# A change to a kernel

A Trainium2 kernel in raw Bass. Each change is traced through the code before it is run; then its result is given, and at the end why.

## The inputs

From the reference program:

~~~python
D_MODEL = 1024
BATCH = 1
SEQ = 1024
DEPTH = 1
CHUNK = 64
HEAD_DIM = 64
SB_HEADS = D_MODEL // 4 // HEAD_DIM
SB_WIDTH = SB_HEADS * HEAD_DIM
SB_BLOCK = 128
LRU_WIDTH = D_MODEL // 2
LRU_BLOCKS = 8
LRU_BLOCK_DIM = LRU_WIDTH // LRU_BLOCKS
LRU_C = 8.0
CONV_WIDTH = 4
SWA_HEADS = D_MODEL // 4 // HEAD_DIM
SWA_KV_HEADS = 2
SWA_GROUP = SWA_HEADS // SWA_KV_HEADS
SWA_WIDTH = SWA_HEADS * HEAD_DIM
SWA_KV_WIDTH = SWA_KV_HEADS * HEAD_DIM
WINDOW = 128
WINDOW_CHUNKS = WINDOW // CHUNK
REL_BUCKETS = 32
REL_MAX_DIST = 128
D_MIX = SB_WIDTH + LRU_WIDTH + SWA_WIDTH
D_IN = 3 * SB_WIDTH + 2 * LRU_WIDTH + SWA_WIDTH + 2 * SWA_KV_WIDTH
D_FF = 4 * D_MODEL
EPS = 1e-6
NEG_INF = -1e30
kernel_name = "hymba_style_sb_rglru_swa_encoder"
_drawn_inputs = setup_inputs
def setup_inputs(seed: int = 0) -> dict:
    key = jax.random.key(seed)
    ks = jax.random.split(key, 20)
    f32 = jnp.float32
    L = DEPTH
    def nrm(k, shape, scale):
        return jax.random.normal(k, shape, f32) * scale
    def gain(k, shape):
        return 1.0 + 0.05 * jax.random.normal(k, shape, f32)
    a0 = jax.random.uniform(ks[10], (L, LRU_WIDTH), f32, 0.9, 0.999)
    return {
        "x": jax.random.normal(ks[0], (BATCH, SEQ, D_MODEL), f32),
        "g_pre_mix": gain(ks[1], (L, D_MODEL)),
        "w_in": nrm(ks[2], (L, D_MODEL, D_IN), D_MODEL ** -0.5),
        "conv_w": nrm(ks[3], (L, CONV_WIDTH, LRU_WIDTH), CONV_WIDTH ** -0.5),
        "conv_b": nrm(ks[4], (L, LRU_WIDTH), 0.01),
        "lru_wa": nrm(ks[5], (L, LRU_BLOCKS, LRU_BLOCK_DIM, LRU_BLOCK_DIM), LRU_BLOCK_DIM ** -0.5),
        "lru_ba": nrm(ks[6], (L, LRU_WIDTH), 0.01),
        "lru_wx": nrm(ks[7], (L, LRU_BLOCKS, LRU_BLOCK_DIM, LRU_BLOCK_DIM), LRU_BLOCK_DIM ** -0.5),
        "lru_bx": nrm(ks[8], (L, LRU_WIDTH), 0.01),
        "lru_lambda": jnp.log(a0) - jnp.log1p(-a0),
        "swa_sinks": nrm(ks[9], (L, SWA_HEADS), 0.5),
        "rel_bias": nrm(ks[11], (REL_BUCKETS, SWA_HEADS), 0.5),
        "g_group": gain(ks[12], (L, D_MIX)),
        "w_out": nrm(ks[13], (L, D_MIX, D_MODEL), D_MIX ** -0.5),
        "g_post_mix": gain(ks[14], (L, D_MODEL)),
        "g_pre_mlp": gain(ks[15], (L, D_MODEL)),
        "w_ff_in": nrm(ks[16], (L, D_MODEL, D_FF), D_MODEL ** -0.5),
        "w_ff_out": nrm(ks[17], (L, D_FF, D_MODEL), D_FF ** -0.5),
        "g_post_mlp": gain(ks[18], (L, D_MODEL)),
    }
def setup_inputs(seed=0):
    import zlib
    import numpy as np
    out = dict(_drawn_inputs(seed))
    spreads = {}
    factors = {'lru_ba': 41.591, 'lru_bx': 29.392, 'swa_sinks': 200.0}
    for name, (base, spread) in spreads.items():
        noise = np.random.default_rng([zlib.crc32(name.encode()), seed]).standard_normal(out[name].shape)
        drawn = base * np.exp(spread * noise) if base else spread * noise
        out[name] = __import__('jax').numpy.asarray(drawn.astype(out[name].dtype))
    for name, factor in factors.items():
        out[name] = (out[name] * factor).astype(out[name].dtype)
    return out
~~~

## The kernel

This version passes the check below. Parts that the changes do not touch are left out, as marked.

~~~python
import math
from contextlib import ExitStack
import numpy as np
import concourse.bass as bass
from concourse import mybir
F32 = mybir.dt.float32
F32R = mybir.dt.float32r
U32 = mybir.dt.uint32
ALU = mybir.AluOpType
ACT = mybir.ActivationFunctionType
AX_X = mybir.AxisListType.X
P = 128
BANK = 512
S = 1024
# ... lines 15 to 27 left out
TOK = S // P
# ... lines 29 to 31 left out
IN_COLS = [768, 1024, 1280, 1536, 0, 256, 1792, 2048, 512]
N_IN = len(IN_COLS)
# ... lines 34 to 41 left out
A_SLOTS, B_SLOTS = 3, 4
# ... lines 43 to 54 left out
def encoder_layer(nc, x, w_in, lru_wa, lru_wx, swa_sinks, rel_bias, w_out, g_post_mix, w_ff_in,
# ... lines 56 to 58 left out
    with ExitStack() as ctx:
        K = 1024
        base = (nc.sbuf_base + 31) // 32 * 32
        ACT_AT, W_AT, STAGE_AT, Y_AT, X_AT, WORK_AT, CONST_AT = (
# ... lines 63 to 94 left out
        b_op = at("b_op", [P, B_SLOTS, 2, 2, BANK], W_AT + 8 * K, F32R)
        a_op = at("a_op", [P, A_SLOTS, 2, 2, BANK], ACT_AT, F32R)
# ... lines 97 to 148 left out
        ps = ctx.enter_context(nc.psum_tensor("ps", [P, 8, BANK], F32))
# ... lines 150 to 196 left out
        y_ready, y_added = sem("y_ready"), sem("y_added")
# ... lines 198 to 203 left out
        a_hi_ready, a_lo_ready, b_hi_ready, b_lo_ready = (
            sem("a_hi_ready"), sem("a_lo_ready"), sem("b_hi_ready"), sem("b_lo_ready"))
# ... lines 206 to 223 left out
                return xr[:, 8 + n, :]
            return y[:, 2 * min(g - 4, 2) + n, :]
        sq_t = [y[:, 0, :], y[:, 1, :]]
        sk_t = [y[:, 2, :], y[:, 3, :]]
        sv_t = [y[:, 4, :], y[:, 5, :]]
        cq_t = y[:, 6:8, :].rearrange("p i n -> p (i n)")
        ck_t, cv_t = xr[:, 8, :], xr[:, 9, :]
        o_t = [work[:, 0, :], work[:, 1, :], *[xr[:, 4 + c, :] for c in range(LRU_TILES)],
               work[:, 2, :], work[:, 3, :]]
        def w_slot(t, slot, kind):
            v = t[:, slot, :]
            return (v.rearrange("p (k n) -> p k n", k=KD) if kind == "in"
                    else v.rearrange("p (k n) -> p k n", k=OUT_K))
        MIX_SETS = ((0, 1), (2, 3), (4, 5), (6, 7))
        N_ROOTS = 1 + len(MIX_SETS)
        BY_TENSOR = {0: 0, 1: 2, 2: 4}
        FINAL = (3, 4, 5, 6, 7)
        GAINED = ((0, 0), (1, 0), (2, 0), (3, 0), (4, 1), (5, 1), (0, 1), (1, 1), (2, 1), (3, 1),
                  (6, 1), (7, 1), (4, 0), (5, 0), (6, 0), (7, 0))
        def gains_of(i):
            return 1 + max(GAINED.index((i, c)) for c in range(2))
        def gained_rows(i):
            return y_gained[(0, 1, 0, 2)[i // 2]][:, i % 2, :]
        def h_rows(i):
            return y[:, i, :] if i < 6 else gained_rows(i)
        DVE_TURNS = (5, 7, 9, 11)
        def turned_bank(t):
            return t if t < 4 else 4 + t % 4
        def turns_off(eng, t):
            by_dve = sum(u <= t for u in DVE_TURNS)
            eng.wait_ge(ut_by_act, t + 1 - by_dve)
            if by_dve:
                eng.wait_ge(ut_by_dve, by_dve)
        def turn_off(eng, t):
            by_dve = sum(u <= t for u in DVE_TURNS)
            if t in DVE_TURNS:
# ... lines 260 to 267 stand in the diff
        ROUNDED = (1, 2, 3, 0)
        Y0 = 6 * TOK
        CONV_AFTER = tuple(8 + 6 * c for c in range(LRU_TILES))
        GATES_AFTER = tuple(f + 2 for f in CONV_AFTER)
        INPUT_AFTER = tuple(f + 3 for f in CONV_AFTER)
        SCAN_AFTER = tuple(f + 4 for f in CONV_AFTER)
        def banks_out(n):
            return TOK * (n if n <= 2 else 2 * n - 2)
        def tile_copied(g, n):
            return 4 * g + 3 + n
        def slot_free(eng, g):
            if 2 <= g < N_IN + 2:
                eng.wait_ge(proj_ready, 4 * (g - 1))
            elif g >= N_IN + 2:
                eng.wait_ge(y_ready, banks_out(g - 1 - N_IN))
        UNITS = [(p, t) for p, ts in ((0, (7, 6, 5, 4, 0, 1, 2, 3)), (1, (4, 5, 6, 7, 3, 2, 1, 0)))
                 for t in ts]
        HEADS = 2 * len(UNITS)
        CHAIN = 4
        LEAD = 3
        def keys(n):
            return P * (UNITS[n // 2][1] + 1)
        def pieces(n):
            return -(-keys(n) // BANK)
        def win_piece(h, c=0):
            return 2 * h + c
        def piece(n, c=0):
            return 8 + sum(pieces(m) for m in range(n)) + c
        def piece_bank(i):
            return 4 + (i if i < 4 else i % 2)
        def turned_slot(i):
            return wt_slots[i % 3]
        WINDOW_ROWS = 2
        FILL_UNITS = (0, 1, 2, 3, 6, 7, 8, 9, 10, 11, 12, 13)
        N_EARLY = WINDOW_ROWS + len(FILL_UNITS)
        SUM_UNIT, SPREAD_UNIT = 4, 8
# ... lines 304 to 312 left out
        LAST_BANKS = 4 * ((N_PRODUCTS - 1) % 2)
# ... lines 314 to 353 left out
        def _(sp):
            def half_granule(dst, src, piece, slot):
                if not (isinstance(piece, int) and piece < 2):
                    sp.wait_ge(w_lo_ready, piece - 1)
                sp.dma_start(dst, src).then_inc(stage_loaded[slot], 16)
# ... lines 359 to 416 left out
            for m, w in enumerate((lru_wa, lru_wx)):
# ... lines 418 to 421 left out
            for g in range(3, N_IN):
                load_in(g, w_in[0], IN_COLS[g])
            for n in range(2):
                load_out(N_IN + n, w_out[0], (2 * P, 4 * P), 512 * n)
            load_out_by_group(N_IN + 2, w_out[0], 0)
            load_out_by_group(N_IN + 3, w_out[0], 512)
# ... lines 428 to 449 left out
            sp.wait_ge(y_ready, 2 * TOK)
            sp.dma_start(wq21[:, :, :], block_of(0, 1, 0)).then_inc(wq_loaded[2], 16)
            for i in range(TOK):
                if i == 4:
                    sp.dma_start(wq12[:, :, :], block_of(0, 0, 1)).then_inc(wq_loaded[1], 16)
                if i == 6:
                    sp.wait_ge(y_ready, Y0)
# ... lines 457 to 484 left out
        def _(pool):
# ... lines 486 to 511 left out
            def sum_squares(grp, tiles):
                pool.wait_ge(grp_sq, sum(len(x) for x in GROUPS[:grp + 1]))
# ... lines 514 to 538 left out
            pool.wait_ge(w_lo_ready, 2 * (N_IN + N_OUT))
# ... lines 540 to 546 left out
        def _(pe):
# ... lines 548 to 588 left out
            def token_major(slot, a_hi, a_lo, s, ks, bank, first=0, last=OUT_K - 1):
                whi, wlo = w_slot(w_hi, slot, "out"), w_slot(w_lo, slot, "out")
# ... lines 591 to 615 left out
            def group_sums(grp, bank, squares):
                pe.wait_ge(sq_summed, grp + 1)
# ... lines 618 to 622 left out
            def square_turns(grp, squares):
                pe.wait_ge(sq_summed, grp + 1)
                for i in range(TOK):
                    mm = nc.tensor.transpose(ps[:, SQUARE_BANKS[grp][i // 4], P * (i % 4):P * (i % 4 + 1)],
# ... lines 627 to 658 left out
            for g in range(1, N_IN):
                pe.wait_ge(w_lo_ready, 2 * (g + 1))
                for half in range(HALVES):
                    for n in range(2):
# ... lines 663 to 669 left out
                        if f == 4 * N_IN - 1:
# ... lines 671 to 685 left out
                        if f == 4 * N_IN - 4:
                            window_scores(0)
                        if f == 4 * N_IN - 3:
                            pe.wait_ge(proj_copied, 4 * N_IN - 3)
# ... lines 690 to 736 left out
            def scores(u):
                p, t = UNITS[u]
                if u == 0:
                    pe.wait_ge(proj_copied, 4 * N_IN)
# ... lines 741 to 777 left out
            def recurrent_out(n, ks=range(OUT_K)):
                g, s = divmod(n, TOK)
                if s == 0 and ks[0] == 0:
                    pe.wait_ge(w_lo_ready, 2 * (N_IN + g + 1))
# ... lines 782 to 792 left out
                mm = token_major((N_IN + g) % 2, f_hi, f_lo, s, ks, bank_out(n))
                if ks[-1] == OUT_K - 1:
                    mm.then_inc(y_ready, 1)
# ... lines 796 to 820 left out
                if u in FILL_UNITS:
                    recurrent_out(row_of(u), range(2, OUT_K))
                if u == SUM_UNIT:
                    square_turns(1, win_sq[:, 0, :])
            recurrent_out(N_EARLY, range(1))
            weighted(len(UNITS) - 1)
            recurrent_out(N_EARLY, range(1, OUT_K))
            for n in range(N_EARLY + 1, 2 * TOK):
                recurrent_out(n)
            def turn_hidden_inputs(ts):
                for t in ts:
                    half, k = divmod(t, KD)
                    pe.wait_ge(hn_ready, 4 * (half + 1))
                    if t < 4:
                        pe.wait_ge(grp_var, 3)
                    elif t < 8:
                        pe.wait_ge(y_added, added_to(Y0))
                    else:
                        turn_off(pe, t - 4)
                    for i in range(4):
                        mm = nc.tensor.transpose(ps[:, turned_bank(t), P * i:P * (i + 1)],
                                                 h_rows(4 * half + i)[:, P * k:P * (k + 1)],
                                                 ident[:, :])
                    mm.then_inc(xt_ready, 1)
            for e, (s, g) in enumerate(OUT_ORDER):
                n = 2 * TOK + 2 * e
                if e == 0:
                    pe.wait_ge(o_copied, 4)
                if s == 0:
                    pe.wait_ge(w_lo_ready, 2 * (N_IN + g + 1))
                for i, k in enumerate((2, 0)):
                    pe.wait_ge(mix_lo, 6 + 2 * i)
                    if n + i >= N_EARLY + 4:
                        pe.wait_ge(y_added, added_to(n + i - 3))
                    token_major((N_IN + g) % 2, act_hi, act_lo, s, (k, k + 1), bank_out(n + i),
# ... lines 856 to 866 stand in the diff
                                    (stat[:, 0, k, cols], stat[:, 1, k, cols]),
                                    (mov[:, 0, k, :], mov[:, 1, k, :]),
                                    fresh and kk == 0 and k == 0, kk == 1 and k == 1, True)
            TURNS_AT = ({4: (4,), 5: (5,), 6: (6,), 7: (7,)},
                        {2: (8,), 3: (9,), 4: (10,), 5: (11,), 6: (12,), 7: (13,)})
            def product(s, i):
                n = PRODUCTS * s + i
                last = n == N_PRODUCTS - 1
                for kk in range(2):
                    pe.wait_ge(a_lo_ready, 2 * n + kk + 1)
                    pe.wait_ge(b_lo_ready, 2 * n + kk + 1)
                    if kk == 0 and n >= 2:
                        if act_reads(n - 1):
                            pe.wait_ge(act_evicted, act_reads(n - 1))
                        if dve_reads(n - 1):
                            pe.wait_ge(dve_evicted, dve_reads(n - 1))
                    if last:
                        continue
                    for k in range(2):
                        for t in range(4):
                            if n == 0:
                                turn_hidden_inputs(TURNS_AT[kk].get(4 * k + t, ()))
                                if kk == 0 and k == 0:
                                    turn_off(pe, t)
                            elif n == 1 and kk == 0 and k == 0:
                                turn_off(pe, 2 * KD - 4 + t)
                            mm = half_product(s, n, kk, k, t, i in FRESH)
                            if kk == 1 and k == 1 and t % 2:
                                mm.then_inc(product_done, 1)
                    if kk == 0:
                        mm.then_inc(half_done, 1)
                if last:
                    for t in range(4):
                        for kk in range(2):
                            for k in range(2):
# ... lines 902 to 918 left out
        def _(act):
# ... lines 920 to 924 left out
            def round_weights(s, slot):
                nc.scalar.copy(w_hi[:, slot, 1024 * s:1024 * (s + 1)], stage[:, s, :])\
                    .then_inc(w_hi_ready, 1)
            def split_hi(g, slot):
                slot_free(act, g)
                for s in range(2):
                    if s and g >= N_IN + 2:
                        act.wait_ge(window_w_loaded, 32 * (g - N_IN - 1))
                    else:
                        act.wait_ge(stage_loaded[s], 16 * (g + 1))
                    round_weights(s, slot)
# ... lines 936 to 951 left out
            def spread_copy():
                act.wait_ge(rs_spread, 1)
                for half in range(2):
                    ins = nc.scalar.copy(rs_row[:, BANK * half:BANK * (half + 1)],
                                         ps[:, 5 + 2 * half, :])
                ins.then_inc(rs_row_ready, 1)
            def group_rsqrt(grp):
                cols = slice(TOK * grp, TOK * (grp + 1))
                act.wait_ge(grp_var, grp + 1)
                after(nc.scalar.activation(ln_var[:, cols], var[:, cols], ACT.Ln))
                nc.scalar.activation(rs0[:, cols], ln_var[:, cols], ACT.Exp, scale=-0.5)\
                    .then_inc(grp_rs0, 1)
# ... lines 964 to 970 left out
            def round_quarter(q):
                s, odd = divmod(q, 2)
                act.wait_ge(stage_loaded[s] if odd else quarter_loaded[s], 16)
                nc.scalar.copy(w_hi[:, 0, BANK * q:BANK * (q + 1)],
# ... lines 975 to 987 left out
            nc.scalar.copy(rel_row, ps[0:4, 4, 0:REL_SPAN + 1]).then_inc(rel_copied, 1)
# ... lines 989 to 1034 left out
            for g in range(N_IN):
                if g == 2:
                    act.wait_ge(band_ready, 1)
                    by_head = ps[:, 5, :].rearrange("p (v a k) -> p v a k", v=2, a=2)
                    for a in range(2):
                        rows = slice(HEAD * a, HEAD * (a + 1))
                        nc.scalar.copy(bias_band[rows, :].rearrange("p (v k) -> p v k", v=2),
# ... lines 1042 to 1045 left out
                if g == N_IN - 2:
# ... lines 1047 to 1049 left out
                if g == N_IN - 1:
# ... lines 1051 to 1058 left out
            def window_value_copies():
                act.wait_ge(cv_turned, 1)
                act.wait_ge(proj_ready, 4 * N_IN)
                for b in range(2):
                    nc.scalar.copy(cvtok[:, 4 * b:4 * b + 4, :], ps[:, 6 + b, :]).then_inc(cv_copied, 1)
# ... lines 1064 to 1074 left out
            def recurrent_row(n):
                g, s = divmod(n, TOK)
                act.wait_ge(y_ready, n + 1)
# ... lines 1078 to 1082 left out
            def window_copies(h):
                if h == 3:
                    act.wait_ge(win_out, 2)
                for c in range(2):
                    act.wait_ge(turned_ready, win_piece(h, c) + 1)
                    nc.scalar.copy(turned_slot(h)[:, BANK * c:BANK * (c + 1)],
                                   ps[:, piece_bank(win_piece(h, c)), :]).then_inc(turned_copied, 1)
            def window_output(part, half):
                n = 2 * part + half
                act.wait_ge(win_out, n + 1)
                nc.scalar.copy(work[:, 2:4, 2 * P * n:2 * P * (n + 1)]
# ... lines 1094 to 1113 left out
            def turned_copies(n):
# ... lines 1115 to 1118 left out
                for c in range(pieces(n)):
                    stop = min(BANK * (c + 1), keys(n))
                    act.wait_ge(turned_ready, piece(n, c) + 1)
                    nc.scalar.copy(turned_slot(n + 4)[:, BANK * c:stop],
# ... lines 1123 to 1127 left out
            def output_copy(chain):
                p, half = chain // 2, 1 - chain % 2
                act.wait_ge(pv_done, CHAIN * (chain + 1))
                nc.scalar.copy(o_t[p][:, BANK * half:BANK * (half + 1)], ps[:, 6, :])\
# ... lines 1132 to 1134 left out
            group_rsqrt(0)
# ... lines 1136 to 1151 left out
            for n in range(HEADS):
# ... lines 1153 to 1174 left out
                if n == SPLIT_HEADS[0]:
                    split_hi(N_IN + 1, (N_IN + 1) % 2)
                if n == SPLIT_HEADS[1]:
                    split_hi(N_IN + 2, N_IN % 2)
            nc.scalar.preload_act_table_set("natural_log_exp_and_others")
            output_copy(len(UNITS) // CHAIN - 1)
            group_rsqrt(1)
# ... lines 1182 to 1186 left out
            split_hi(N_IN + 3, (N_IN + 1) % 2)
            group_rsqrt(2)
# ... lines 1189 to 1201 left out
            def turned(ts):
                for t in ts:
                    half, k = divmod(t, KD)
                    act.wait_ge(xt_ready, t + 1)
                    nc.scalar.activation(ut[half][:, k, :], ps[:, turned_bank(t), :], ACT.Copy,
                                         scale=g_pre_mlp_c[:, k:k + 1]).then_inc(ut_by_act, 1)
# ... lines 1208 to 1212 left out
                    if i in (P1, P2, P4):
                        name, t = {P1: ("f11", f11), P2: ("f12", f12), P4: ("f22", f22)}[i]
                        act.wait_ge(f_ready, f_count(s, name))
                    else:
                        name, t = {P6: ("S2", f11), P5: ("S1", f21), P7: ("S3", a_sum),
                                   P3: ("S4", f12)}[i]
                        act.wait_ge(sums_ready, sum_count(s, name))
                    return t[:, ks, :]
                if i in (P1, P2, P4):
                    first = 4 * (i != P1) + 2 * kk
                    half = int(i == P4)
                    if s == 0:
                        turns_off(act, KD * half + first + 1)
                    return ut[half][:, first:first + 2, :]
                if i == P5:
                    act.wait_ge(sums_ready, 3)
                    return ut[1][:, ks, :]
                name, t = {P6: ("S2", a_sum), P7: ("S3", f21), P3: ("S4", a_sum)}[i]
                if s == 0 and i == P6 and kk == 0:
                    act.wait_ge(half_summed, 2)
                else:
                    act.wait_ge(sums_ready, sum_count(s, name))
                return t[:, ks, :]
            def b_source(s, i, kk):
                ks = slice(2 * kk, 2 * kk + 2)
                if i in (P1, P2, P3):
                    block, t = {P1: (0, wq11), P2: (2, wq21), P3: (3, wq22)}[i]
                    act.wait_ge(wq_loaded[block], 16 * (s + 1))
                else:
                    name, t = {P6: ("T2", wq11), P5: ("T1", w_sum), P7: ("T3", wq12),
                               P4: ("T4", wq21)}[i]
                    act.wait_ge(sums_ready, sum_count(s, name))
                return t[:, ks, :]
            def round_a(n, kk):
                half = 2 * n + kk
# ... lines 1248 to 1260 stand in the diff
                    round_b(n, kk)
            def evict(n):
                s, i = divmod(n, PRODUCTS)
                if i not in (P1, P6, P5, P4) or s % 2 and s > 1:
                    return
                if s == 1 and i == P1:
                    for t in range(6, TOK):
                        act.wait_ge(h_stored[t], 16)
                if s % 2 == 0 and i == P1 and s:
                    act.wait_ge(a_lo_ready, halves(s - 1, P4))
                    act.wait_ge(sums_ready, sum_count(s - 1, "T1"))
                if s % 2 == 0 and i == P4:
                    act.wait_ge(a_lo_ready, halves(s, P7))
                for pair in range(2):
                    act.wait_ge(product_done, 2 * n + pair + 1)
                    ts = slice(2 * pair, 2 * pair + 2)
                    if s % 2:
                        first = 2 * pair + (0 if i in (P1, P6) else 4)
                        c = 0 if i in (P1, P4) else 1
                        dst = y[:, first:first + 2, BANK * c:BANK * (c + 1)]
                    else:
                        dst = {P1: f11, P6: f12, P5: f22, P4: f21}[i][:, ts, :]
                    b = 4 * (n % 2) + 2 * pair
                    if s % 2 == 0 and i == P4:
                        nc.scalar.activation(dst, ps[:, b:b + 2, :], ACT.Relu)\
                            .then_inc(act_evicted, 1)
                    else:
                        nc.scalar.copy(dst, ps[:, b:b + 2, :]).then_inc(act_evicted, 1)
                if s % 2 == 0 and i == P4:
                    act.wait_ge(act_evicted, act_reads(n + 1))
                    nc.scalar.activation(f21[:, :, :], f21[:, :, :], ACT.Square)\
                        .then_inc(f_ready, 1)
            n_relu = [0]
            def relu_squared(s, i):
                f = {P2: f11, P7: f22, P3: f12}[i]
                act.wait_ge(dve_evicted, dve_reads(PRODUCTS * s + i + 1))
                n_relu[0] += 1
                nc.scalar.activation(f[:, :, :], f[:, :, :], ACT.Relu).then_inc(f_relu, 1)
                act.wait_ge(f_relu, n_relu[0])
                nc.scalar.activation(f[:, :, :], f[:, :, :], ACT.Square).then_inc(f_ready, 1)
            mix_squares(0)
            mix_squares(1)
            mix_root(0)
            mix_squares(2)
            scaled(0)
            scaled(1)
            mix_squares(3)
            mix_root(1)
            mix_squares(4)
            scaled(2)
# ... lines 1311 to 1329 stand in the diff
            turned((12, 13, 14, 15))
            round_operands(1, [1])
            SQUARES_AT = {1: (6,), 2: (7,), 3: (0,), 4: (1,), 5: (2,), 6: (3,), 7: (4,), 8: (5,)}
            def late_squares(i, c, total):
                n_squares[0] += 1
                act.wait_ge(sumsq_ready, n_squares[0] - 1)
                src = (y[:, i, BANK * c:BANK * (c + 1)] if total is sumsq_b or i < 4
                       else ps[:, LAST_BANKS + i - 4, :])
                nc.scalar.activation(junk_late[:, BANK * c:BANK * (c + 1)], src, ACT.Square,
                                     accum_out=total[:, i:i + 1]).then_inc(sumsq_ready, 1)
            def seed(i, bank):
                nc.scalar.copy(ps[:, bank:bank + 2, :].rearrange("p b n -> p (b n)"),
                               h_back[0][:, i, :]).then_inc(h_seeded, 1)
            last = PRODUCTS * (STAGES - 1)
            for n in range(N_PRODUCTS):
                s, i = divmod(n, PRODUCTS)
                if n:
                    evict(n - 1)
                    if n + 1 < N_PRODUCTS:
                        round_operands(n + 1)
                    for t in SQUARES_AT.get(n, ()):
                        scaled_squares(t)
                if s % 2 == 0 and i in (P6, P3, P4):
                    relu_squared(s, i - 1 if i != P6 else P2)
                if n == last + P7:
                    act.wait_ge(a_lo_ready, halves(STAGES - 1, P7))
                    act.wait_ge(dve_evicted, dve_reads(last + P2 + 1))
                    for i in range(4):
                        late_squares(i, 0, sumsq_b)
                if n == last + P3:
                    act.wait_ge(dve_evicted, dve_reads(last + P7 + 1))
                    for i in range(4, TOK):
                        late_squares(i, 1, sumsq_b)
            act.wait_ge(sumsq_ready, n_squares[0])
            def last_squares(i):
                act.wait_ge(product_done, 2 * (N_PRODUCTS - 1) + i - 3)
# ... lines 1366 to 1398 left out
            for i, bank in BY_TENSOR.items():
                act.wait_ge(sums_in_banks, i + 1)
                nc.scalar.copy(y[:, i, :], ps[:, bank:bank + 2, :].rearrange("p b n -> p (b n)"))\
                    .then_inc(out_by_act, 1)
        @block.vector
        def _(dve):
# ... lines 1405 to 1409 left out
            def rest_weights(g, s, slot):
                dve.wait_ge(w_hi_ready, 2 * g + s + 1)
                cols = slice(1024 * s, 1024 * (s + 1))
                nc.vector.tensor_tensor(w_lo[:, slot, cols], stage[:, s, :],
                                        w_hi[:, slot, cols].bitcast(F32), ALU.subtract)\
                    .then_inc(w_lo_ready, 1)
            def split_lo(g, slot):
                for s in range(2):
                    rest_weights(g, s, slot)
# ... lines 1419 to 1431 left out
            def group_variance(grp, bank):
                cols = slice(TOK * grp, TOK * (grp + 1))
                dve.wait_ge(grp_sum, grp + 1)
                nc.vector.tensor_scalar(var[:, cols], ps[:, bank, 0:TOK],
                                        1.0 / (P * len(GROUPS[grp])), EPS, ALU.mult, ALU.add)\
                    .then_inc(grp_var, 1)
            def turned_variance(grp):
                cols = slice(TOK * grp, TOK * (grp + 1))
                dve.wait_ge(grp_sum, grp + 1)
                for half, bank in enumerate(SQUARE_BANKS[grp]):
                    first = TOK * grp + 4 * half
                    ins = nc.vector.tensor_reduce(
                        var[:, first:first + 4],
                        ps[:, bank, :].rearrange("p (i k) -> p i k", k=P), AX_X, ALU.add)
                after(ins)
                nc.vector.tensor_scalar(var[:, cols], var[:, cols],
                                        1.0 / (P * len(GROUPS[grp])), EPS, ALU.mult, ALU.add)\
                    .then_inc(grp_var, 1)
            def group_rsqrt(grp):
                dve.wait_ge(grp_rs0, grp + 1)
                newton(slice(TOK * grp, TOK * (grp + 1))).then_inc(grp_rstd, 1)
                dve.wait_ge(grp_rstd, grp + 1)
# ... lines 1454 to 1477 left out
            split_lo(1, 1)
# ... lines 1479 to 1532 left out
            def copy_scaled(g, half, n):
                dve.wait_ge(proj_ready, 4 * g + 2 * half + n + 1)
                toks = slice(BANK * half, BANK * (half + 1))
                src = ps[:, proj_bank(g, n, half), :]
                scale = SCALE if g in (4, CQ) else 1.0
                if g != CQ:
                    ins = nc.vector.scalar_tensor_tensor(
                        out=proj_tile(g, n)[:, toks], in0=src, scalar=scale, in1=rs_row[:, toks],
                        op0=ALU.mult, op1=ALU.mult)
                else:
                    own = cq_t[HEAD * n:HEAD * (n + 1), S * half:S * (half + 1)]\
                        .rearrange("p (c a q) -> p a c q", a=2, q=CHUNK)
                    for a in range(2):
                        rows = slice(HEAD * a, HEAD * (a + 1))
                        ins = nc.vector.scalar_tensor_tensor(
                            out=own[:, a], in0=src[rows, :].rearrange("p (c q) -> p c q", q=CHUNK),
# ... lines 1549 to 1605 left out
            for g in range(N_IN):
                for half in range(HALVES):
                    for n in range(2):
# ... lines 1609 to 1618 left out
                        if f == 4 * N_IN - 4:
# ... lines 1620 to 1626 left out
                        if f == 4 * N_IN - 3:
# ... lines 1628 to 1632 left out
                        if f == 4 * N_IN - 2:
                            rest_recurrent(2)
                            rest_recurrent(3)
                if g < N_IN - 1:
                    split_lo(g + 2, g % 2)
# ... lines 1638 to 1645 left out
                                             backward(sb_mask, S - keys(n) + 1, keys(n) - 1),
                                             1.0, ALU.mult, ALU.max).then_inc(left_scanned, 1)
                dve.wait_ge(left_scanned, n + 1)
                dve.wait_ge(beta_masked, n + 1)
                nc.vector.tensor_tensor(w[:, 0:keys(n) - 1], w[:, 0:keys(n) - 1],
                                        left[:, 1:keys(n)], ALU.mult).then_inc(w_ready, 1)
            group_rsqrt(0)
            shift_v()
            window_norm(2)
            window_norm(3)
            value_copies(0)
            def recurrent_row(n):
                g, s = divmod(n, TOK)
                dve.wait_ge(y_ready, n + 1)
                dst = (y_early if s < 4 else y)[:, s, BANK * g:BANK * (g + 1)]
                nc.vector.tensor_scalar(dst, ps[:, bank_out(n), :], rstd[:, s:s + 1], None,
                                        ALU.mult).then_inc(y_added, 1)
            dve.wait_ge(tables_ready, 2)
            for n in range(HEADS):
                u, a = divmod(n, 2)
                stick(n)
                if n == 0:
                    value_copies(1)
                if n - CHAIN in MIX_HEADS:
                    k = MIX_HEADS.index(n - CHAIN)
                    rest_group(4 + k, 6 + k, act_hi, act_lo, 2 + k)
                if n == SPLIT_HEADS[0] + CHAIN:
                    split_lo(N_IN + 1, (N_IN + 1) % 2)
                if n == SPLIT_HEADS[1] + CHAIN:
                    split_lo(N_IN + 2, N_IN % 2)
                if n == 2 * SUM_UNIT + 5:
                    turned_variance(1)
            left = list(range(N_EARLY, 2 * TOK))
            for k in range(2):
                rest_group(6 + k, k, act_hi, act_lo, k)
# ... lines 1681 to 1687 stand in the diff
                    dve.wait_ge(xb_loaded[j // 2], 64)
                rsqrt(slice(tiles[0], tiles[-1] + 1), 2 + j)
                for i in tiles:
                    if i < TOK - 1:
                        dve.wait_ge(y_gain_done, i + 1)
                    else:
                        dve.wait_ge(last_gained, 1)
                    nc.vector.scalar_tensor_tensor(
                        out=y[:, i, :], in0=gained_rows(i), scalar=rstd[:, i:i + 1],
                        in1=x_again[:, i, :] if i < 4 else work[:, i - 4, :],
                        op0=ALU.mult, op1=ALU.add).then_inc(h_ready, 1)
            def gained_last():
                i = TOK - 1
                dve.wait_ge(y_added, mixed(i))
                nc.vector.tensor_tensor(gained_rows(i), y[:, i, :], rs_row[:, :], ALU.mult)\
                    .then_inc(last_gained, 1)
            def mix_rows(e, grps=(1, 2)):
                s, g = OUT_ORDER[e]
                cols = slice(BANK * (g % 2), BANK * (g % 2 + 1))
                for grp in grps:
                    n = 2 * TOK + 2 * e + grp - 1
                    dve.wait_ge(y_ready, n + 1)
                    if e == 0 and grp == 1:
# ... lines 1711 to 1719 stand in the diff
                        in1=(y_early if grp == 1 and s < 4 else y)[:, s, cols],
                        op0=ALU.mult, op1=ALU.add).then_inc(y_added, 1)
            def turned(ts):
                for t in ts:
                    half, k = divmod(t, KD)
                    dve.wait_ge(xt_ready, t + 1)
                    nc.vector.tensor_scalar(ut[half][:, k, :], ps[:, turned_bank(t), :],
                                            g_pre_mlp_c[:, k:k + 1], None, ALU.mult)\
                        .then_inc(ut_by_dve, 1)
            def a_source(s, i, kk):
                ks = slice(2 * kk, 2 * kk + 2)
                if s % 2:
                    return {P1: f11, P2: f12, P6: f11, P5: f21, P7: a_sum, P3: f12,
                            P4: f22}[i][:, ks, :]
                if i in (P1, P2, P4):
                    first = 4 * (i != P1) + 2 * kk
                    return ut[int(i == P4)][:, first:first + 2, :]
# ... lines 1737 to 1750 stand in the diff
                nc.vector.tensor_tensor(slot[:, 1], src, slot[:, 0].bitcast(F32),
                                        ALU.subtract).then_inc(b_lo_ready, 1)
            def rest_operands(n, kks=range(2)):
                if n == N_PRODUCTS:
                    return
                for kk in kks:
                    rest_a(n, kk)
                    rest_b(n, kk)
            def block_sum(s, name):
                u11, u12, u21, u22 = ut[0][:, 0:4], ut[0][:, 4:8], ut[1][:, 0:4], ut[1][:, 4:8]
                if name[0] == "T":
                    out, a, b = {"T1": (w_sum, wq12, wq11), "T2": (wq11, wq22, w_sum),
                                 "T3": (wq12, wq22, wq12), "T4": (wq21, wq21, wq11)}[name]
                    for block in {"T1": (0, 1), "T2": (3,), "T3": (), "T4": ()}[name]:
                        dve.wait_ge(wq_loaded[block], 16 * (s + 1))
                    if name != "T1":
                        dve.wait_ge(sums_ready, sum_count(s, "T2" if name == "T4" else "T1"))
                elif s % 2:
                    out, a, b = {"S1": (f21, f21, f22), "S2": (f11, f21, f11),
                                 "S3": (a_sum, f22, f11), "S4": (f12, f12, f11)}[name]
                    if name == "S1":
                        dve.wait_ge(f_ready, f_count(s, "f21"))
                    else:
                        dve.wait_ge(sums_ready, sum_count(s, "S1" if name == "S2" else "S2"))
                else:
                    out, a, b = {"S1": (u21, u21, u22), "S2": (a_sum, u21, u11),
                                 "S3": (f21, u22, a_sum), "S4": (a_sum, u12, a_sum)}[name]
                    if name == "S1":
                        turns_off(dve, 2 * KD - 1)
                    else:
                        dve.wait_ge(sums_ready, 3 if name == "S2" else sum_count(s, "S2"))
                nc.vector.tensor_tensor(out[:, :, :], a[:, :, :], b[:, :, :],
                                        ALU.add if name == "S1" else ALU.subtract)\
                    .then_inc(sums_ready, 1)
            def first_sum(name, kk):
# ... lines 1786 to 1814 left out
                           P3: (0, 1), P4: (1, 0)}[i]
                if s == 1:
                    if i in (P1, P6, P5, P4):
                        return
                    copied = {P2: P1, P7: P5, P3: P6}[i]
                    dve.wait_ge(act_evicted, act_reads(PRODUCTS * s + copied + 1))
                elif s == 3 and i == P4:
                    dve.wait_ge(act_evicted, act_reads(PRODUCTS * (s - 1)))
                dve.wait_ge(dve_evicted, n_evicted[0])
                for pair in range(2):
                    dve.wait_ge(product_done, 2 * n + pair + 1)
                    first = 4 * half + 2 * pair
                    added(y[:, first:first + 2, BANK * c:BANK * (c + 1)],
                          4 * (n % 2) + 2 * pair)
                    if s == STAGES - 1 and i == P7:
                        n_evicted[0] += 1
                        banks = ps[:, LAST_BANKS + 2 * pair:LAST_BANKS + 2 * pair + 2, :]
                        nc.vector.tensor_tensor(banks, banks, y[:, first:first + 2, 0:BANK],
                                                ALU.add).then_inc(dve_evicted, 1)
            def evict(n):
                s, i = divmod(n, PRODUCTS)
                if s % 2:
                    evict_output(n, s, i)
                else:
                    evict_hidden(n, s, i)
            n_gained = [0]
            def gained_half(i, c):
                assert GAINED[n_gained[0]] == (i, c)
                n_gained[0] += 1
                cols = slice(BANK * c, BANK * (c + 1))
                src = y[:, i, cols]
                if i >= 4 and c == 0:
                    dve.wait_ge(product_done, 2 * (N_PRODUCTS - 1) + i - 3)
                    dve.wait_ge(sumsq_ready, 4 * TOK + i + 1)
                    src = ps[:, LAST_BANKS + i - 4, :]
                nc.vector.tensor_tensor(out_gained[i // 2][:, i % 2, cols], src, rs_row[:, cols],
# ... lines 1851 to 1870 stand in the diff
            rest_operands(1, [0])
            block_sum(0, "T2")
            rest_operands(1, [1])
            first_sum("S1", 0)
            first_sum("S2", 0)
            first_sum("S1", 1)
            for n in range(N_PRODUCTS):
                s, i = divmod(n, PRODUCTS)
                if s % 2 and i == P1:
                    block_sum(s, "T2")
                    block_sum(s, "S1")
                if n == PRODUCTS * (STAGES - 1) + P3:
                    evict(n - 1)
                    rest_operands(n + 1, [0])
                    dve.wait_ge(b_lo_ready, halves(s, P3))
                    dve.wait_ge(dve_evicted, n_evicted[0])
                    gained_half(4, 1)
                    gained_half(5, 1)
                    rest_operands(n + 1, [1])
                elif n == P2:
                    rest_operands(n + 1, [0])
                    first_sum("S2", 1)
                    rest_operands(n + 1, [1])
                elif n:
                    if i != P2:
                        rest_operands(n + 1, [0])
                    evict(n - 1)
                    rest_operands(n + 1, range(2) if i == P2 else [1])
                for name in (SUMS_AT if s < STAGES - 1 else LAST_SUMS_AT)[i]:
                    if name == "T1":
                        if s + 1 < STAGES:
                            block_sum(s + 1, name)
                    elif n == 0:
                        pass
                    elif name != "S1" and (s and s % 2 == 0 or name != "T2"):
# ... lines 1906 to 1997 left out
~~~

## The check

Each version is built for the chip and then run in the instruction-level simulator with its race detector on. The run must end, and the outputs must be finite and agree with the reference within bounds. A version can fail by a data race, a semaphore race, a deadlock, NaN or inf, wrong values, a read of memory that it has not written, or a refusal by the build. The simulator fills memory that was never written with NaN and refuses most reads of bytes that still belong to an earlier tile.

## Change 1, to the kernel above

~~~diff
--- before.py
+++ after.py
@@ -260,8 +260,12 @@
                 eng.wait_ge(ut_by_dve, by_dve)
             else:
                 eng.wait_ge(ut_by_act, t + 1 - by_dve)
-        OUT_ORDER = ((0, 2), (1, 2), (0, 3), (1, 3)) + tuple((s, g) for s in range(2, TOK)
-                                                             for g in (2, 3))
+        OUT_ORDER = ((0, 2), (1, 2), (2, 2), (0, 3), (1, 3), (2, 3)) + tuple(
+            (s, g) for s in range(3, TOK) for g in (2, 3))
+        def a_slot(half):
+            return a_op[:, (2 - half) % A_SLOTS]
+        def b_slot(half):
+            return b_op[:, (3, 1, 0, 2)[half % B_SLOTS]]
         def mixed(i):
             return added_to(2 * TOK + 2 * (OUT_ORDER.index((i, 3)) + 1))
         GROUPS = ((2, 3, 4, 5), (6, 7), (0, 1))
@@ -856,11 +860,11 @@
                                 first=k, last=k + 1).then_inc(y_ready, 1)
                 if e == 0:
                     square_turns(2, work[:, 4, :])
-                if e == len(OUT_ORDER) - 2:
+                if e == len(OUT_ORDER) - 4:
                     turn_hidden_inputs((0, 1, 2, 3))
             def half_product(s, n, kk, k, t, fresh):
                 half = 2 * n + kk
-                a, b = a_op[:, (half + 2) % A_SLOTS], b_op[:, (half + 3) % B_SLOTS]
+                a, b = a_slot(half), b_slot(half)
                 cols = slice(P * t, P * (t + 1))
                 stat, mov = (a, b) if s % 2 else (b, a)
                 return three_passes(ps[:, 4 * (n % 2) + t, :],
@@ -1248,13 +1252,13 @@
                 src = a_source(*divmod(n, PRODUCTS), kk)
                 if half >= A_SLOTS:
                     half_read(act, half - A_SLOTS)
-                nc.scalar.copy(a_op[:, (half + 2) % A_SLOTS, 0], src).then_inc(a_hi_ready, 1)
+                nc.scalar.copy(a_slot(half)[:, 0], src).then_inc(a_hi_ready, 1)
             def round_b(n, kk):
                 half = 2 * n + kk
                 src = b_source(*divmod(n, PRODUCTS), kk)
                 if half >= B_SLOTS:
                     half_read(act, half - B_SLOTS)
-                nc.scalar.copy(b_op[:, (half + 3) % B_SLOTS, 0], src).then_inc(b_hi_ready, 1)
+                nc.scalar.copy(b_slot(half)[:, 0], src).then_inc(b_hi_ready, 1)
             def round_operands(n, kks=range(2)):
                 for kk in kks:
                     round_a(n, kk)
@@ -1311,19 +1315,22 @@
             scaled(3)
             mix_squares(5)
             mix_root(2)
+            turned((0, 1))
+            round_a(0, 0)
+            turned((2, 3))
             act.wait_ge(h_ready, 6)
             round_b(0, 0)
             mix_squares(6)
-            turned((0, 1))
-            round_a(0, 0)
-            turned((2, 3))
+            act.wait_ge(y_ready, Y0 - 2)
+            round_b(0, 1)
+            act.wait_ge(y_ready, Y0 - 1)
+            round_a(0, 1)
             mix_squares(7)
             mix_root(3)
             scaled(4)
             scaled(5)
-            round_operands(0, [1])
+            turned((4,))
             scaled(6)
-            turned((4,))
             scaled(7)
             turned((6, 8, 10))
             round_operands(1, [0])
@@ -1681,7 +1688,8 @@
             group_rsqrt(1)
             for n in left:
                 recurrent_row(n)
-            split_lo(N_IN + 3, (N_IN + 3) % 2)
+            rest_weights(N_IN + 3, 0, (N_IN + 3) % 2)
+            turned_variance(2)
             def mix_tiles(j):
                 tiles = MIX_SETS[j]
                 if j in (0, 2):
@@ -1711,9 +1719,6 @@
                         dve.wait_ge(row_copied, N_EARLY)
                     if grp == 2 or s >= 4:
                         dve.wait_ge(y_added, added_to(n))
-                    if e == 0 and grp == 2:
-                        turned_variance(2)
-                        group_rsqrt(2)
                     nc.vector.scalar_tensor_tensor(
                         out=y[:, s, cols], in0=ps[:, bank_out(n), :],
                         scalar=rstd[:, TOK * grp + s:TOK * grp + s + 1],
@@ -1737,14 +1742,14 @@
                 return {P6: a_sum, P5: ut[1], P7: f21, P3: a_sum}[i][:, ks, :]
             def rest_a(n, kk):
                 half = 2 * n + kk
-                slot = a_op[:, (half + 2) % A_SLOTS]
+                slot = a_slot(half)
                 dve.wait_ge(a_hi_ready, half + 1)
                 nc.vector.tensor_tensor(slot[:, 1], a_source(*divmod(n, PRODUCTS), kk),
                                         slot[:, 0].bitcast(F32), ALU.subtract)\
                     .then_inc(a_lo_ready, 1)
             def rest_b(n, kk):
                 half = 2 * n + kk
-                slot = b_op[:, (half + 3) % B_SLOTS]
+                slot = b_slot(half)
                 src = {P1: wq11, P2: wq21, P6: wq11, P5: w_sum, P7: wq12, P3: wq22,
                        P4: wq21}[n % PRODUCTS][:, 2 * kk:2 * kk + 2, :]
                 dve.wait_ge(b_hi_ready, half + 1)
@@ -1851,20 +1856,24 @@
                                         ALU.mult).then_inc(out_gain_done, 1)
             SUMS_AT = (("T2", "S1", "S2"), ("T3",), ("S3",), ("S4",), ("T4",), (), ("T1",))
             LAST_SUMS_AT = (("T2", "S1", "S2"), ("T3",), ("S3", "T4"), ("S4",), (), (), ())
-            mix_rows(0)
-            for j in range(3):
-                for e in range(4 * j + 1, 4 * j + 5):
+            mix_rows(0, (1,))
+            group_rsqrt(2)
+            mix_rows(0, (2,))
+            rest_weights(N_IN + 3, 1, (N_IN + 3) % 2)
+            for j, es in enumerate((range(1, 6), range(6, 9), range(9, 13))):
+                for e in es:
                     mix_rows(e)
                 mix_tiles(j)
             mix_rows(13)
             rest_b(0, 0)
+            rest_a(0, 0)
             mix_rows(14)
             mix_rows(15, (1,))
-            rest_a(0, 0)
+            rest_b(0, 1)
             mix_rows(15, (2,))
             gained_last()
+            rest_a(0, 1)
             mix_tiles(3)
-            rest_operands(0, [1])
             turned((5, 7))
             block_sum(0, "T1")
             turned((9, 11))
~~~

### Trace

1. Hunks in order.
 - OUT_ORDER now issues (2,2) before (0,3). `a_slot` gives halves 0,1,2,3 slots 2,1,0,2 (before 2,0,1,2). `b_slot` gives 3,1,0,2 (before 3,0,1,2).
 - PE turns 0..3 move from after e=14 to after e=12.
 - The PE, ACT and DVE operand accessors use the new helpers.
 - ACT: `turned((0, 1))`, `round_a(0, 0)` and `turned((2, 3))` come before the `h_ready` wait. `round_b(0, 1)` follows y_ready 46 and `round_a(0, 1)` follows y_ready 47. `turned((4,))` comes before `scaled(6)`.
 - DVE: the last weight split is halved around `mix_rows(0)`, and `turned_variance(2)` and `group_rsqrt(2)` are hoisted. The mix groups become 1..5, 6..8, 9..12, and `rest_a(0, 0)` and the rests of half 1 come earlier.

2. OUT_ORDER by index: 0 (0,2), 1 (1,2), 2 (2,2), 3 (0,3), 4 (1,3), 5 (2,3), 6 (3,2), 7 (3,3), 8 (4,2), 9 (4,3), 10 (5,2), 11 (5,3), 12 (6,2), 13 (6,3), 14 (7,2), 15 (7,3). `mixed(i)` looks up its index, so row 0 is done at e=3, row 2 at e=5, row 3 at e=7, row 5 at e=11, row 7 at e=15. Rows 0,1 are complete before `mix_tiles(0)` (e through 5), rows 2,3 before `mix_tiles(1)` (through 8), rows 4,5 before `mix_tiles(2)` (through 12). No e is lost: 0, 1..12, 13, 14, 15.

3. Does hoisting `turned_variance(2)` before `mix_rows(0)` block? It waits on grp_sum 3, from `square_turns(2, ...)` inside PE's e=0. For e=0, n is 16 and 17, and N_EARLY = 14, so `n + i >= N_EARLY + 4` is false and no y_added is needed. The weight wait is `2 * (N_IN + g + 1)` = 24, met by the third output split. The mix_lo waits are fed by `rest_group(4 + k, ...)` and `rest_group(6 + k, ...)`, which come earlier on DVE. PE can therefore reach the squares. sq_summed 3 comes from a sum whose call is left out. Pool's `wait_ge(w_lo_ready, 26)` follows the lines of that helper, and the order of the call cannot be seen. If the call came after that wait, DVE would stall, since the 26th increment now follows the variance.

4. The late half of the weights. PE first needs 26 at e=3, `s == 0`. DVE gives 25 before the variance and 26 after `mix_rows(0, (2,))`. PE e=1 (n=18,19) needs rows added through 15 and 16. At e=2, n=20 needs 17 and n=21 needs 18, both given by `mix_rows(0)`. Then e=3 gets w_lo 26, and n=22 needs 19 from `mix_rows(1)`. ACT's `split_hi(N_IN + 3, ...)` stands before its `group_rsqrt(2)`, so w_hi 26 does not depend on grp_var 3. No cycle there.

5. Values of group 2: `mix_rows(0, (1,))` uses only group 1's rstd. `group_rsqrt(2)` runs next and waits for grp_rstd 3, then group 2 is added. ACT's Ln waits for grp_var 3. Each rstd exists before its reader.

6. PE turns 0..3 after e=12. They wait hn_ready 4 and grp_var 3. Rows 0..3 are normalised by scaled(0..3), which precede `mix_squares(5)` on ACT and need h_ready through 4 from `mix_tiles(1)`, reached on e=8. PE has issued all of that by e=12. Then `turned((0, 1))` gets xt_ready 2. DVE's `mix_tiles(2)` needs `mix_root(2)`, which is still before the turns on ACT. No cycle.

7. Banks of those turns: `turned_bank(t)` is 0..3. Could an output row sit there? The earlier version turned after e=14 with n=43,44,45 possibly unread (the wait for 45 gives only 42), and n=46,47 follow. Those residues cover the four-bank rotation, which points to banks 4..7 for late outputs; `bank_out` is left out. Group squares in banks 0..3 are closed by `grp_var, 3`. Turn 4 into bank 4 waits `y_added, added_to(Y0)`.

8. Slot aliasing. b_op starts at W_AT + 8 K, with 8 KiB slots: slot 0 at 8..16 K, slot 1 at 16..24 K, slot 2 at 24..32 K, slot 3 at 32..40 K. At y_ready 46 PE has finished n ≤ 45, so g=2 (weight slot 11 % 2 = 1) is dead, while e=15 still reads weight slot 0, hi and lo. Is 16..24 K inside weight slot 1? With hi and lo interleaved per slot it is hi of slot 1. With plain w_hi then w_lo it would be w_lo slot 0, a race. The `at` lines are left out. In the plain layout the former slot 0 would already be weight slot 1, so the swap to 1 would serve nothing. The interleaved reading is the one that explains it, but it is inferred.

9. a_op slot 1 is ACT_AT + 8..16 K, tiles 2,3 of a four-tile, 1024-token fp32 tensor at ACT_AT. y_ready 47 means the pass over k 2,3 of e=15 is done; n=47 reads tiles 0,1. The Trainium skill's page "TensorE: Matmul & The Clock Gate" says matmuls complete in program order, so 47 is a full completion. The count and slot agree.

10. `round_a(0, 0)` now writes a_op slot 2 after e=12 instead of after e=14. Before, e=15 could still be reading every live mix tile and weight slot 0 beside that write, so slot 2 holds neither of these. Weight slot 1 would be the only newly exposed candidate among PE's reads. In either layout of step 8, W_AT itself starts with slot 0, so slot 2 running into W_AT would have raced already.

11. `turned((0, 1))` writes ut[0] before h_ready 6. Does ut[0] alias something `mix_tiles(2)` reads (work rows, gained rows, x)? The address of ut is left out. `round_b(0, 0)` keeps `act.wait_ge(h_ready, 6)`, so its own overlay is still guarded. For ut, nothing printed closes it.

12. Semaphores of the halves: a_hi order is half 0 then 1; b_hi is half 0 then 1. DVE rests b0, a0, b1, a1, the same order per semaphore. `round_a(0, 1)` needs `turns_off(act, 3)`, ut_by_act 4, met by `turned((2, 3))`. DVE `rest_b(0, 1)` waits b_hi 2, which needs y_ready 46. PE's n=47 needs y_added through 44, given by `mix_rows(13)` ahead of all rests. `mix_squares(6)` needs the same. No cycle.

13. Reuse afterwards: a slots have period 3 and b slots period 4, matching `half - A_SLOTS` and `half - B_SLOTS`. Halves 2 and 3 are rounded after `mix_squares(7)`, when all output matmuls are done. `turned((4,))` needs hn_ready 4, Y0, and product 0's first operands, whose rests precede; `scaled(6)` is not needed. Turn 8 needs hn_ready 8, which `scaled(7)` gives after it.

14. Weighing: the printed order has no cycle, and counts and slots agree with the waits 46 and 47. The riskiest new access is `round_b(0, 1)` into b slot 1 during e=15, closed by `act.wait_ge(y_ready, Y0 - 2)` if the inferred layout holds. Next is the early ut[0] write. A pass is the forecast; if it fails, a data race on one of those overlays would come first.

Verdict before the run: it passes the check (chance of passing: 71 in 100).

### Result

The version failed with a data race.

~~~text
RaceCondition: Single-core race (core 0)
WRITE(b_op_73) without proper synchronization with prior op READ(w_lo_81) which is PE instruction #1792, but this WRITE is only synchronized with PE instructions through #1784.
Prior Instruction I-2590 :  PE Matmult out=[dt.float32@ps_set+2048:[[4096, 128], [1, 512]]] in=[dt.float32r@w_lo_81_set:[[4096, 128], [1, 512]], dt.float32r@act_hi_49_set+896:[[8192, 128], [1, 128]]] start_tensor_calc=False stop_tensor_calc=False tile_size=(128, 128) tile_position=(0, 0) 
Current Instruction I-6382 : ACT TensorCopy wait:S[wq_loaded0]>=16 out=[dt.float32r@b_op_73_set+2048:[[8192, 128], [1, 1024]]] in=[dt.float32@wq11_79_set+1024:[[2048, 128], [1, 1024]]]  update:S[b_hi_ready]++1
~~~

## Trying a fix

Step 8 names this race under its plain layout. PE #1792 reads w_lo slot 0 and act_hi+896, token row 7, hence e=15; b_op+2048 is slot 1, half 1. Wait 46 covers only #1784. Slot 0, likely w_hi slot 1, is dead then; a_slot needs no edit: its wait, 47, fits.

~~~diff
--- before.py
+++ after.py
@@ -266,5 +266,5 @@
             return a_op[:, (2 - half) % A_SLOTS]
         def b_slot(half):
-            return b_op[:, (3, 1, 0, 2)[half % B_SLOTS]]
+            return b_op[:, (3, 0, 1, 2)[half % B_SLOTS]]
         def mixed(i):
             return added_to(2 * TOK + 2 * (OUT_ORDER.index((i, 3)) + 1))
~~~

Half 1 goes to b slot 0, over weights last read by e=14, which y_ready 46 covers. The table stays a permutation of period 4, so the reuse waits still fit, and slots 1 and 2 are first written by halves 2 and 3, after every output matmul. The left-out address of w_hi is a small risk. The larger one is a hidden fault in what follows: round_a(0, 1), or turned((4,)) writing ut[0] while mix_tiles(3) may still read. Chance of passing: 85 in 100.

The patched version passed the check.

The patched version passes, so the wait for 46 is enough for slot 0, and the fault is cured. The line gives half 1 the slot it had before the change, so the swap of b slots is given up, while the early `round_b(0, 1)` stays. That slot 0 lies over `w_hi` slot 1 remains an inference about left-out lines. The patched version was not run on a chip.

## Why change 1 failed

The rule is the message's: a write over bytes that another engine still reads must be ordered after that read, by a wait that the read's completion is needed to meet, directly or through other waits. Before the change, half 1 was rounded only by `round_operands(0, [1])`, after `mix_squares(7)`, and in slot 0. The architecture page of the Trainium skill calls unsynchronised access by two engines a real hazard, so a chip could multiply by overwritten weights (not run).

The trace in hindsight. Step 8 went wrong. It computed the right range and named the plain layout as "a race", then dismissed it because "the swap to 1 would serve nothing". That judges by presumed purpose. The printed code indexes two separate tensors, `w_hi[:, slot, cols]` and `w_lo[:, slot, cols]`, each with a slot dimension of 8 KiB per slot. The message's row step of 4096 elements for `w_lo` is two slots of 2048, so its slots lie side by side and the interleaved layout cannot arise. With the two tensors filling 32 K from W_AT in either order, 16 K to 24 K is slot 0 of one of them.

Step 14 rested on the same inference. Step 9 called the activation tensor four tiles. The message's row step of 8192 elements makes it eight tiles of 1024, and a_op slot 1 is still tiles 2 and 3, if that tensor starts at ACT_AT, which the left-out lines would show.

Steps 4, 7 and 12 read `added_to` one too high: `mix_rows` waits for `added_to(n)` before it adds bank n itself, so `added_to(m)` covers only the banks before m. PE's n = 18 and 19 need the adds through 14 and 15, its n = 45 leaves 42 possibly unread as well, and its n = 47 needs the adds through 43, which is what `mix_rows(13)` gives. The order those steps found still holds.

The doubts of steps 3 and 11, the sum's call order and the early `ut[0]` write, stand in the patched version, where the check did not object.

To carry over. When a change permutes the slots of an overlay written early, compute each slot's byte range against the slot dimension of the tensors beneath, and compare the last matmul that reads that range with the count waited for; do not choose a layout because it would explain the edit.
